# A change to a kernel

A Trainium2 kernel in raw Bass. Each change is traced through the code before it is run; then its result is given, and at the end why.

## The inputs

From the reference program:

~~~python
D_MODEL = 2048
BATCH = 1
SEQ = 256
DEPTH = 1
CHUNK = 64
N_META = 16
Q_BLOCK = 128
EPS = 1e-6
D_SSM = D_MODEL // 2
SSM_GROUP = 16
N_SSM_GROUPS = D_SSM // SSM_GROUP
SSM_STATE = 64
DT_MIN = 1e-3
DT_MAX = 1e-1
MLA_HEADS = 8
QK_NOPE = 128
QK_ROPE = 64
V_HEAD = 128
Q_LORA = 512
KV_LORA = 256
D_ATTN = MLA_HEADS * V_HEAD
ROPE_BASE = 10000.0
D_MIX = D_SSM + D_ATTN
D_IN = D_SSM + Q_LORA + KV_LORA + QK_ROPE
D_FF = 5504
CONV_W = 3
_first_inputs = first_inputs
_narrow_inputs = first_inputs
DEPTH_2 = 2
HEAD_DIM = 128
N_MIXERS = 4
HEADS_PER_MIXER = D_MODEL // HEAD_DIM // N_MIXERS
GROUP_WIDTH = HEADS_PER_MIXER * HEAD_DIM
MIX_WIDTH = N_MIXERS * GROUP_WIDTH
ROPE_THETA = 500000.0
ROPE_FRACTION = 4
NSA_KV_WIDTH = HEAD_DIM
NSA_CMP_BLOCK = 32
NSA_CMP_STRIDE = 16
NSA_CMP_HIDDEN = 256
NSA_SLC_BLOCK = 64
NSA_TOPK = 16
NSA_LOCAL_BLOCKS = 2
NSA_WINDOW = 512
DIFF_QK_DIM = HEAD_DIM // 2
D_FF_2 = 5632
CONV_WIDTH = 3
NEG_INF = -1e30
FORCE_SCORE = 1e9
def setup_inputs(seed=0):
    out = dict(first_inputs(seed))
    for name, value in second_inputs(seed + 1).items():
        if name != "x":
            out[name + "_2"] = value
    return out
def setup_inputs(seed=0):
    import zlib
    import numpy as np
    out = dict(_drawn_inputs(seed))
    spreads = {}
    factors = {'lam_re': 3.229,
     'norm_mix_pre_2': 8.0,
     'norm_mix_post_2': 8.0,
     'norm_mlp_pre_2': 8.0,
     'norm_mlp_post_2': 8.0,
     'nsa_pe_k_2': 8.0,
     'nsa_pe_v_2': 8.0,
     'nsa_cmp_k1_2': 8.0,
     'nsa_cmp_k2_2': 8.0,
     'nsa_cmp_v1_2': 8.0,
     'nsa_cmp_v2_2': 7.11,
     'fox_forget_bias_2': 8.0,
     'diff_lambda_2': 8.0,
     'diff_norm_2': 64.0,
     'mlp_conv_b_2': 28.234}
    for name, (base, spread) in spreads.items():
        noise = np.random.default_rng([zlib.crc32(name.encode()), seed]).standard_normal(out[name].shape)
        drawn = base * np.exp(spread * noise) if base else spread * noise
        out[name] = jnp.asarray(drawn.astype(out[name].dtype))
    for name, factor in factors.items():
        out[name] = (out[name] * factor).astype(out[name].dtype)
    return out
~~~

## The kernel

This version passes the check below. Parts that the changes do not touch are left out, as marked.

~~~python
import math
from contextlib import ExitStack
import concourse.bass as bass
import numpy as np
from concourse import mybir
F32 = mybir.dt.float32
F32R = mybir.dt.float32r
ALU = mybir.AluOpType
ACT = mybir.ActivationFunctionType
P = 128
D = 2048
DC = D // P
TILE = 2048
RAW = 4
EPS = 1e-6
NEG = -1e30
META, SEQ = 16, 256
# ... lines 18 to 27 left out
T2 = SEQ
FF2 = 5632
PASSES2 = (16, 14, 14)
# ... lines 31 to 36 left out
N1 = sum(TILES1.values()) + 2 * sum(PASSES1) + DC * len(PASSES1)
TILES2 = dict(a=11, cmp=9, b=12, c=12, d=12, w_out=16)
N2 = sum(TILES2.values()) + 2 * sum(PASSES2) + DC * len(PASSES2)
# ... lines 40 to 46 left out
V2 = {}
_at = 0
for _name, _n in (("mix_pre", 16), ("mix_post", 16), ("mlp_pre", 16), ("mlp_post", 16), ("diff_norm", 1),
                  ("pe_k", 32), ("pe_v", 32), ("conv0", 88), ("conv1", 88), ("conv2", 88), ("conv_b", 88),
                  ("forget", 4), ("lam", 4), ("lam_init", 1), ("one_less_init", 1)):
    V2[_name] = _at
# ... lines 53 to 74 left out
class Tile:
# ... lines 76 to 79 left out
    def slot(self, ahead=0):
        return (self.r + ahead) % RAW
# ... lines 82 to 84 left out
    at = first
# ... lines 86 to 97 left out
class Builder:
    def __init__(self, nc, ctx):
        self.nc, self.ctx = nc, ctx
        self.base = 16512
# ... lines 102 to 105 left out
    def at(self, name, shape, offset, dtype=F32):
        self.serial += 1
        return self.nc.alloc_sbuf_tensor_at(f"{name}_{self.serial}", shape, dtype, offset=self.base + offset)
R_RAW = 0
R_WHI = R_RAW + RAW * TILE * 4
R_X = R_WHI + RAW * TILE * 4
CH = T1 * 4
R_XN = R_X + 16 * CH
R_F = R_XN + 32 * CH
R_Y = R_F + 32 * CH
R_C = R_Y + 16 * CH
R_C_SIZE = NC2 * 4 + 64
R_V = R_C + (R_C_SIZE + 31) // 32 * 32
R_S = R_V + (max(NV1, NV2) * 4 + 31) // 32 * 32
R_END = 212800
def build(nc, ins, outs, dbg=None, upto=None):
    ctx = ExitStack()
    with ctx:
        b = Builder(nc, ctx)
        assert R_S + 24000 < R_END, (R_S, R_END)
# ... lines 126 to 129 left out
        w_used = sem("w_used")
        bank_free = sem("bank_free")
        stream_sems = [*w_loaded, w_hi, w_lo, w_used, bank_free]
# ... lines 133 to 137 left out
        G = [ctx.enter_context(nc.psum_tensor(f"gemm{s}", [P, 512], F32)) for s in range(RAW)]
        A = [ctx.enter_context(nc.psum_tensor(f"att{s}", [P, 512], F32)) for s in range(4)]
        stream = ins["stream"]
        class Phase:
            def __init__(self, name):
                self.name = name
            def __enter__(self):
                self.ctx = ExitStack()
                self.sems = []
                self.block = self.ctx.enter_context(nc.Block())
                return self
            def sem(self, name):
                s = nc.alloc_semaphore(f"{self.name}_{name}")
                self.sems.append(s)
                return s
            def __exit__(self, *a):
# ... lines 154 to 158 left out
                b.old_sems = self.sems
# ... lines 160 to 163 left out
        def sp_loads(sp, limit, base, total):
            last = min(limit, total)
            if last <= b.issued:
                return
            def load(t):
                if t.r >= RAW:
                    sp.wait_ge(w_used, t.n - (RAW - 1))
                row = base + t.n
                sp.dma_start(raw[:, t.slot(), :], stream[bass.ds(row, 1) if not isinstance(row, int) else slice(row, row + 1)]
                             .rearrange("o p n -> (o p) n")).then_inc(w_loaded[t.slot()], 16)
# ... lines 174 to 176 left out
        def split_hi(act, t, ahead):
            act.wait_ge(w_loaded[t.slot(ahead)], t.loaded(ahead))
            if t.r + ahead >= RAW:
                act.wait_ge(w_used, t.n + (ahead - RAW + 1))
            act.copy(whi[:, t.slot(ahead), :], raw[:, t.slot(ahead), :]).then_inc(w_hi, 1)
        def split_lo(dve, t, ahead):
            dve.wait_ge(w_hi, t.n + (ahead + 1))
            dve.tensor_tensor(wlo[:, t.slot(ahead), :], raw[:, t.slot(ahead), :],
                              whi[:, t.slot(ahead), :].bitcast(F32), ALU.subtract).then_inc(w_lo, 1)
        def product(pe, out, left, right, nk, start=True, stop=True):
            for k in range(nk):
# ... lines 188 to 190 left out
                m = pe.matmul(out, ll, rh, start=False, stop=(stop and k == nk - 1))
            return m
        def weights(t, lo, n):
            return whi[:, t.slot(), lo:lo + n], wlo[:, t.slot(), lo:lo + n]
        def gemm(name, n0, n1, base, total, pe_tile, evac, act_tile=None, sems=(), flat=False, table=None, pe_end=None, act_end=None):
            with Phase(name) as ph:
                S = {k: ph.sem(k) for k in sems}
                tail = 4 if n1 + 2 > total else 0
                head = n1 - n0 if flat else max(0, RAW - n0)
                @ph.block.sync
                def _(sp):
                    clear_old(sp)
                    sp_loads(sp, n1 + RAW, base, total)
                @ph.block.scalar
                def _(act):
# ... lines 206 to 208 left out
                    def step(t):
                        if table and (t.r - n0) % 4 == 0:
                            act.activation(unused[:, :], eps[:, :], table)
                        if t.r + 2 < total:
                            split_hi(act, t, 2)
                        if act_tile:
                            act_tile(act, t, S)
# ... lines 216 to 219 left out
                def _(dve):
# ... lines 221 to 223 left out
                    def step(t):
                        if t.r + 2 < total:
                            split_lo(dve, t, 2)
                        dve.wait_ge(w_used, t.n + 1)
                        m = evac(dve, t, S)
                        if m is None:
                            dve.sem_inc(bank_free, 1)
                        else:
                            m.then_inc(bank_free, 1)
                    tiles(dve, n0, n1, step, head, tail)
                @ph.block.tensor
                def _(pe):
                    def step(t):
                        pe.wait_ge(w_lo, t.n + 1)
                        if t.r >= RAW:
                            pe.wait_ge(bank_free, t.n - (RAW - 1))
                        pe_tile(pe, t, S).then_inc(w_used, 1)
# ... lines 241 to 246 stand in the diff
                               lambda k: (xh[:, k, :], xl[:, k, :]), nk)
            return pe_tile
        def rms_norm(name, src, gains, chunks, T, dim, hi=None, lo=None, out=None, add=None, scratch=R_S, setup=None):
            with Phase(name) as ph:
                sq = b.at("sq", [P, 4, T], scratch)
                tmp = b.at("normed", [P, 4, T], scratch + 4 * CH)
                std = b.at("std", [P, T], scratch + 8 * CH)
                rstd = b.at("rstd", [P, T], scratch + 9 * CH)
                ready = ph.sem("ready")
                squared = ph.sem("squared")
                summed = ph.sem("summed")
                rooted = ph.sem("rooted")
                inverted = ph.sem("inverted")
                scaled = ph.sem("scaled")
                high = ph.sem("high")
                low = ph.sem("low")
                low_dve = ph.sem("low_dve")
                by_dve = lambda c: c % 4 == 1
                by_pool = lambda c: sum(1 for i in range(c + 1) if not by_dve(i))
                def finish(eng, c, dve_turn):
# ... lines 267 to 271 left out
                    elif add:
                        eng.wait_ge(scaled, c + 1)
                        m = eng.tensor_tensor(add(c), add(c), tmp[:, c % 4, :], ALU.add)
# ... lines 275 to 283 left out
                def _(act):
# ... lines 285 to 291 left out
                    act.activation(std[:, :], A[0][:, 0:T], ACT.Sqrt, bias=eps[:, 0:1], scale=1.0 / dim).then_inc(rooted, 1)
                    if hi:
                        for c in range(chunks):
                            act.wait_ge(scaled, c + 1)
                            act.activation(hi(c), tmp[:, c % 4, :], ACT.Copy).then_inc(high, 1)
                @ph.block.tensor
                def _(pe):
                    for c in range(chunks):
                        pe.wait_ge(squared, c + 1)
                        pe.matmul(A[0][:, 0:T], cst("ones", 128), sq[:, c % 4, :], start=(c == 0),
# ... lines 302 to 307 left out
                def _(dve):
# ... lines 309 to 313 left out
                    for c in range(chunks):
                        if (hi or add) and c >= 4:
# ... lines 316 to 319 left out
                        dst = tmp[:, c % 4, :] if (hi or add) else out(c)
# ... lines 321 to 326 left out
        def attention(name, units, n_groups, take_out, at):
            with Phase(name) as ph:
                Sm = b.at("masked", [P, 2, T1], at)
                Pr = b.at("probs", [P, 3, T1], at + 2 * CH)
                PT = b.at("probs_t", [P, 2, 3 * 128], at + 5 * CH)
                dg = b.at("diag", [P, 2, 128], at + 5 * CH + 3072)
                st = b.at("stats", [P, 4, 4], at + 5 * CH + 3072 + 1024)
# ... lines 334 to 340 left out
                copied = ph.sem("copied")
# ... lines 342 to 355 left out
                def _(pe):
                    def scores(u):
# ... lines 358 to 361 left out
                        for j, (l, r, c0) in enumerate(prs):
                            m = pe.matmul(A[u % 2][0:x["nq"], c0:c0 + r.shape[-1]], l, r, start=(j == 0),
                                          stop=(j == len(prs) - 1), skip_group_check=True)
                        m.then_inc(scored, 1)
                    def turn(u):
                        x = units[u]
                        pe.wait_ge(diag, u + 1)
                        if u >= 2:
                            pe.wait_ge(copied, u - 1)
# ... lines 371 to 374 left out
                    def value(u):
                        x = units[u]
                        pe.wait_ge(copied, u + 1)
# ... lines 378 to 381 left out
                        for j, (k0, kn) in enumerate(x["keys"]):
                            m = pe.matmul(G[g % 2][:, 0:x["nq"]], x["values"][j], PT[0:kn, u % 2, j * 128:j * 128 + x["nq"]],
                                          start=(x["first"] and j == 0), stop=(x["last"] and j == nkt - 1))
                        m.then_inc(valued, 1)
                    for s in range(U + 3):
# ... lines 387 to 390 left out
                        if s >= 3:
                            value(s - 3)
                @ph.block.vector
                def _(dve):
                    def mask(u):
                        x = units[u]
                        nq, nk = x["nq"], x["nk"]
# ... lines 398 to 400 left out
                        dve.tensor_tensor_reduce(Sm[0:nq, u % 2, 0:nk], A[u % 2][0:nq, 0:nk], x["mask"], 1.0, -3e38,
                                                 ALU.add, ALU.max, st[0:nq, 0, u % 4:u % 4 + 1]).then_inc(masked, 1)
# ... lines 403 to 420 left out
                    def out(u):
                        g = units[u]["group"]
                        if u == ends[g]:
                            take_out["dve"](dve, g, G[g % 2], units[u], taken_hi, valued, u + 1).then_inc(taken, 1)
# ... lines 425 to 432 left out
                def _(act):
                    for s in range(U + 4):
                        if s < U:
                            x = units[s]
                            nq, nk = x["nq"], x["nk"]
# ... lines 438 to 440 left out
                            act.activation(Pr[0:nq, s % 3, 0:nk], Sm[0:nq, s % 2, 0:nk], ACT.Exp,
                                           bias=st[0:nq, 1, s % 4:s % 4 + 1],
                                           accum_out=st[0:nq, 2, s % 4:s % 4 + 1]).then_inc(expd, 1)
                        if 2 <= s < U + 2:
# ... lines 445 to 457 left out
                            for q, (kn, c, w) in enumerate(todo):
                                m = act.activation(PT[0:kn, u % 2, c:c + w], A[2 + u % 2][0:kn, c:c + w], ACT.Copy)
                            m.then_inc(copied, 1)
                        if s >= 4:
                            u = s - 4
                            g = units[u]["group"]
                            if u == ends[g] and take_out.get("act"):
                                take_out["act"](act, g, G[g % 2], units[u], valued, u + 1).then_inc(taken_hi, 1)
        def rope(name, chunks, T, rot, cos, sin, at, dests=None):
            with Phase(name) as ph:
                t0 = b.at("rope_a", [P, 2, T], at)
                t1 = b.at("rope_b", [P, 2, T], at + 2 * CH)
# ... lines 470 to 478 left out
                def _(pe):
                    for c, x in enumerate(chunks):
                        if c >= 2:
                            pe.wait_ge(by_sin, c - 1)
                        pe.matmul(A[c % 2][:, 0:T], rot, x, start=True, stop=True).then_inc(swapped, 1)
# ... lines 484 to 490 left out
                def _(dve):
                    for c, x in enumerate(chunks):
# ... lines 493 to 495 left out
                        dve.tensor_tensor(t1[:, c % 2, :], A[c % 2][:, 0:T], sin, ALU.mult).then_inc(by_sin, 1)
                        dve.wait_ge(by_sin, c + 1)
                        dve.wait_ge(by_cos, c + 1)
                        dve.tensor_tensor(dests_[c], t0[:, c % 2, :], t1[:, c % 2, :], ALU.add).then_inc(added, 1)
# ... lines 500 to 508 left out
        xT = b.at("xT", [P, DC, T1], R_X)
        xh = b.at("xh", [P, DC, T1], R_XN, F32R)
        xl = b.at("xl", [P, DC, T1], R_XN + 16 * CH, F32R)
# ... lines 512 to 518 left out
        R_LAT = R_S + 3 * 4096
        R_ATT1 = R_LAT + CH
        base = 0
        total = N1
        def load1(sp, ready):
            for k, (dst, src) in enumerate(((xT[:, :, :], ins["hT"].rearrange("p (c t) -> p c t", c=DC)),
                                            (c1[:, :], ins["const1"]), (v1[:, :], ins["vec1"]))):
                sp.dma_start(dst, src).then_inc(ready, 16)
            sp_loads(sp, RAW, base, total)
# ... lines 528 to 532 left out
        rms_norm("norm_mix", lambda c: xT[:, c, :], g1("mix"), DC, T1, D, hi=lambda c: xh[:, c, :],
                 lo=lambda c: xl[:, c, :], setup=load1)
        if upto == "norm1":
            dump([(dbg[0], xh[:, :, :].bitcast(F32)), (dbg[1], xl[:, :, :].bitcast(F32))])
# ... lines 537 to 540 left out
        def to_chunk(dst, T, scale=None):
            def evac(dve, t, S):
                return dve.tensor_scalar(dst(t.i), G[t.slot()][:, 0:T], 1.0 if scale is None else scale, None, ALU.mult)
            return evac
        def chunk_of(buf):
            return lambda i: buf[:, i, :] if isinstance(i, int) else buf[:, bass.ds(i, 1), :].rearrange("p o t -> p (o t)")
# ... lines 547 to 568 left out
        def lowrank(name, n0, count, nk, lat_hi, lat_lo, take, values=False):
            windows = (0, 128, T1 - 128)
            jobs = 6 if values else 16 // nk
            with Phase(name) as ph:
# ... lines 573 to 583 left out
                def _(dve):
                    for i in range(count):
# ... lines 586 to 589 left out
                        dve.sem_inc(bank_free, 1)
                        split_lo(dve, Tile(n0 + i, 0, n0), 2)
                @ph.block.tensor
                def _(pe):
                    for i in range(count):
# ... lines 595 to 610 left out
                        pe.sem_inc(w_used, 1)
# ... lines 612 to 626 left out
        for h in range(HEADS1):
            half = slice(64 * (h % 2), 64 * (h % 2) + 64)
            for i, (q0, nq) in enumerate(QT1):
                nk = KEYS1[i]
# ... lines 631 to 649 left out
        cnt = b.at("turns", [P, 2, STEPS * 32], R_XN + 26624 + 2304)
        BT = b.at("b_turned", [P, 2, 8, 128], R_S)
        Cw = b.at("c_weights", [P, 3, 1024], R_S + 8192)
        rot = b.at("rotations", [P, 2, STEPS, 32], R_S + 20480)
        mag = b.at("magnitude", [P, 32], R_S + 20480 + 2304)
        assert R_S + 20480 + 2304 + 128 < R_END - 64
        with Phase("s5_setup") as ph:
# ... lines 657 to 683 left out
            def _(act):
# ... lines 685 to 691 left out
                for k in range(4):
                    act.wait_ge(turned, 4 * k + 4)
                    act.activation(BT[:, k // 2, 4 * (k % 2):4 * (k % 2) + 4, :].rearrange("p c n -> p (c n)"), A[k][:, :],
                                   ACT.Copy).then_inc(bt_done, 1)
# ... lines 696 to 704 left out
            def _(dve):
# ... lines 706 to 717 left out
                link(dve.tensor_scalar(cnt[:, 0, :], ang[:, 0, :], 1 / TWO_PI, 0.25, ALU.mult, ALU.add))
                link(dve.tensor_scalar(cnt[:, 1, :], ang[:, 1, :], 1 / TWO_PI, None, ALU.mult))
                link(dve.tensor_scalar(cnt[:, :, :], cnt[:, :, :], MAGIC, None, ALU.add))
                link(dve.tensor_scalar(cnt[:, :, :], cnt[:, :, :], -MAGIC, None, ALU.add))
                for part in (PI1, PI2, PI3):
                    link(dve.scalar_tensor_tensor(out=ang[:, :, :], in0=cnt[:, :, :], scalar=-part, in1=ang[:, :, :],
                                                  op0=ALU.mult, op1=ALU.add))
                link(dve.tensor_scalar(ang[:, 0, :], ang[:, 0, :], math.pi / 2, None, ALU.add))
# ... lines 726 to 732 left out
                dve.tensor_scalar(LBR, LBR, -1.0, None, ALU.add)
                link(dve.tensor_tensor(DEN, DEN, T_A, ALU.add))
# ... lines 735 to 739 left out
                dve.tensor_tensor(FR, FR, T_A, ALU.add)
# ... lines 741 to 750 left out
                dve.tensor_tensor(bbar[:, 1, :], bbar[:, 1, :], bt_[:, 1, :], ALU.add).then_inc(bbar_done, 1)
        tab = b.at("rotation_table", [P, 2, 16, T1], R_F)
        tmp_c = b.at("table_tmp_c", [P, 16, 144], R_XN)
        tmp_s = b.at("table_tmp_s", [P, 16, 144], R_XN + 9216)
        rotated = b.at("rotated", [P, 2, 2, T1], R_XN)
        part_ = b.at("rotate_tmp", [P, 2, 4, T1], R_XN + 4 * CH)
        scanned = b.at("scanned", [P, 2, 2, T1], R_XN + 12 * CH)
        prod = b.at("products", [P, 2, 4, T1], R_XN + 16 * CH)
        def s5_table(half):
            with Phase(f"s5_table{half}") as ph:
# ... lines 761 to 765 left out
                turn = lambda a, j, w: rot[:, a, j, 16 * half:16 * half + 16].unsqueeze(2).to_broadcast([P, 16, w])
# ... lines 767 to 782 left out
                def _(pool):
                    build_part(pool, 1, sin_to, cos_to, sin_part, tmp_s, 1, 0, ALU.add)
        def s5_main(half):
            with Phase(f"s5_main{half}") as ph:
# ... lines 787 to 794 left out
                banks = [*A, G[2], G[3]]
# ... lines 796 to 801 left out
                def _(pe):
                    def feed(q):
                        c, j = divmod(16 * half + q, 4)
# ... lines 805 to 810 left out
                    def readout(q):
                        gq = 16 * half + q
# ... lines 813 to 816 left out
                        for k, w in enumerate((0, 1, 2, 2)):
                            m = pe.matmul(G[c % 2][32 * j:32 * j + 32, 0:T1], Cw[:, w, 32 * gq:32 * gq + 32],
# ... lines 819 to 837 left out
                def _(dve):
# ... lines 839 to 846 left out
                    def rotate(q):
# ... lines 848 to 850 left out
                        dve.tensor_tensor(rotated[:, q % 2, 0, :], part_[:, q % 2, 0, :], part_[:, q % 2, 1, :], ALU.add)
                        dve.tensor_tensor(rotated[:, q % 2, 1, :], part_[:, q % 2, 2, :], part_[:, q % 2, 3, :],
                                          ALU.subtract).then_inc(turned, 1)
                    def scan_(q):
# ... lines 855 to 857 left out
                        r = mag[:, 16 * half + q:16 * half + q + 1].to_broadcast([P, T1])
                        for part in range(2):
                            dve.tensor_tensor_scan(scanned[:, q % 2, part, :], r, rotated[:, q % 2, part, :], 0.0,
                                                   ALU.mult, ALU.add).then_inc(scan, 1)
                    def take(q):
                        c = (16 * half + q) // 4
                        dve.wait_ge(read, q + 1)
                        dve.scalar_tensor_tensor(out=u1[:, c, :], in0=u1[:, c, :], scalar=g1("d_skip")(c),
                                                 in1=G[c % 2][:, 0:T1], op0=ALU.mult, op1=ALU.add).then_inc(taken, 1)
# ... lines 867 to 877 left out
        for half in range(2):
            s5_table(half)
            s5_main(half)
# ... lines 881 to 883 left out
        gh = b.at("g_hi", [P, 8, T1], R_XN, F32R)
        gl = b.at("g_lo", [P, 8, T1], R_XN + 8 * CH, F32R)
        with Phase("gelu1") as ph:
# ... lines 887 to 892 left out
            def _(act):
                for c in range(8):
                    act.activation(u1[:, c, :], u1[:, c, :], ACT.Gelu_apprx_tanh).then_inc(made, 1)
                for c in range(8):
                    act.wait_ge(made, c + 1)
                    act.activation(gh[:, c, :], u1[:, c, :], ACT.Copy).then_inc(high, 1)
# ... lines 899 to 903 left out
        gate = b.at("gate", [P, 2, 2, T1], R_S)
        def glu_tile(pe, t, S):
            for e in range(2):
                bank = (G, A)[e][t.slot()]
                m = product(pe, bank[:, 0:T1], lambda k: weights(t, k * 256 + e * P, P),
                            lambda k: (gh[:, k, :], gl[:, k, :]), 8)
            return m
        def glu_act(act, t, S):
            act.wait_ge(w_used, t.n + 1)
            if t.i >= 2:
                act.wait_ge(bank_free, t.n - 1)
            for e in range(2):
                c = 2 * t.i + e
                m = act.activation(gate[:, t.i % 2, e, :], (G, A)[e][t.slot()][:, 0:T1], ACT.Sigmoid,
# ... lines 918 to 925 left out
        gemm("w_glu", n, n + 4, base, total, glu_tile, glu_evac, glu_act, sems=("gated",))
        n += 4
        fh1 = b.at("f_hi", [P, 16, T1], R_F, F32R)
        fl1 = b.at("f_lo", [P, 16, T1], R_F + 16 * CH, F32R)
        for k, gname in enumerate(("ssm", "attn")):
            rms_norm(f"norm_{gname}", lambda c: u1[:, 8 * k + c, :], g1(gname), 8, T1, 1024,
                     hi=lambda c: fh1[:, 8 * k + c, :], lo=lambda c: fl1[:, 8 * k + c, :])
        if upto == "mix":
            dump([(dbg[0], fh1[:, :, :].bitcast(F32))])
            return
        def add_chunk(buf_of, T):
            def evac(dve, t, S):
                return dve.tensor_tensor(buf_of(t.i), buf_of(t.i), G[t.slot()][:, 0:T], ALU.add)
            return evac
        x_of = chunk_of(xT)
        gemm("w_out1", n, n + 16, base, total, full_tile(fh1, fl1, T1), add_chunk(x_of, T1))
        n += 16
        rms_norm("norm_ffn1", x_of, g1("ffn"), DC, T1, D, hi=lambda c: xh[:, c, :], lo=lambda c: xl[:, c, :])
        def feed_forward(name, n, passes, T, xh, xl, fh, fl, vec, vmap, both, silu, down_evac, base, total):
            cv = b.at("conv", [P, 2, T], R_S)
# ... lines 946 to 951 stand in the diff
                col = lambda key, k: (vec[:, vmap[key] + k:vmap[key] + k + 1] if isinstance(k, int)
# ... lines 953 to 959 stand in the diff
                                             op0=ALU.mult, op1=ALU.add).then_inc(S["conv"], 1)
                    dve.wait_ge(S["conv"], done + 2)
                    return dve.scalar_tensor_tensor(out=dst[:, 2:T], in0=u[:, 0:T - 2], scalar=col("conv0", k),
                                                    in1=dst[:, 2:T], op0=ALU.mult, op1=ALU.add)
                def evac(dve, t, S, off=off):
                    odd = (t.r - n) % 2
                    jr = (t.r - n) // 2
                    j = jr + 2 * t.g if not isinstance(t.g, int) or t.g else jr
                    if not odd:
                        return convolve(dve, t, cg[:, jr % 2, :], j + off, S, j * steps)
                    if both:
                        convolve(dve, t, cv[:, jr % 2, :], j + (off + F), S, j * 4 + 2).then_inc(S["value"], 1)
                        dve.wait_ge(S["value"], j + 1)
                        val = cv[:, jr % 2, :]
                    else:
                        val = G[t.slot()][:, 0:T]
                    dve.wait_ge(S["acted"], j + 1)
                    dve.tensor_tensor(hid[:, jr % 2, :], ac[:, jr % 2, :], val, ALU.mult).then_inc(S["hid"], 1)
                    dve.wait_ge(S["hid"], j + 1)
                    f_hi, f_lo = chunk_of(fh)(j), chunk_of(fl)(j)
                    dve.tensor_scalar(f_hi, hid[:, jr % 2, :], 1.0, None, ALU.mult).then_inc(S["fhi"], 1)
# ... lines 981 to 995 stand in the diff
        n = feed_forward("ffn1", n, PASSES1, T1, xh, xl, fh1, fl1, v1, V1, False, True, lambda p: add_chunk(x_of, T1), base, total)
        assert n == N1, (n, N1)
        if upto == "ffn1":
            dump([(dbg[0], xT[:, :, :])])
            return
        rms_norm("norm_final", x_of, g1("final"), DC, T1, D, out=x_of)
        if upto == "block1":
            dump([(dbg[0], xT[:, :, :])])
            return
        c2 = b.at("const2", [P, NC2], R_C)
        v2 = b.at("vec2", [P, NV2], R_V)
# ... lines 1007 to 1016 stand in the diff
        k4 = b.at("k4", [P, 4, T2], R_Y + K4)
        v4 = b.at("v4", [P, 2, 512], R_Y + 2 * K4)
        qr = b.at("q_turned", [P, 4, T2], R_Y + 3 * K4)
        kvc = b.at("kv_compress", [P, 2, T1], R_Y + 2 * K4)
        kvs = b.at("kv_rest", [P, 4, T2], R_Y + K4)
        R_FREE = R_S + 10240
        small = b.at("small", [P, 2, 16], R_FREE)
        gates = b.at("gates", [P, 2, 12], R_FREE + 128)
        flog = b.at("log_forget", [P, 4, 8], R_FREE + 256)
        lamb = b.at("lambda", [P, 16], R_FREE + 384)
        kcmp = b.at("k_cmp", [P, CMPW], R_FREE + 512)
        vcmp = b.at("v_cmp", [CMPW, 128], R_FREE + 640)
        tb = b.at("blocks", [P, 512], R_FREE + 1280)
        hidg = b.at("cmp_hidden", [CMPW, 2, 256], R_FREE + 1280)
        BW = 512 + 7 * CMPW
        tbh = b.at("blocks_hi", [P, 2, BW], R_FREE + 1280 + 2048, F32R)
        tbl = b.at("blocks_lo", [P, 2, BW], R_FREE + 1280 + 2048 + 5120, F32R)
# ... lines 1034 to 1036 left out
        upright = b.at("upright", [P, 2, T2], R_S)
        def g2(name):
            return lambda c: v2[:, V2[name] + c:V2[name] + c + 1]
        def flush(sems):
            with nc.Block() as blk:
                @blk.sync
                def _(sp):
                    for s in [*b.old_sems, *sems]:
# ... lines 1045 to 1048 left out
        def layer(l, base, stop=None):
            total = N2
            b.issued = 0
            def load2(sp, ready):
                row = bass.ds(l, 1) if not isinstance(l, int) else slice(l, l + 1)
                sp.dma_start(v2[:, :], ins["vec2"][row].rearrange("o p n -> (o p) n")).then_inc(ready, 16)
                sp.dma_start(c2[:, :], ins["const2"]).then_inc(ready, 16)
                sp_loads(sp, RAW, base, total)
            load2.count = 32
            rms_norm("mix_pre", X, g2("mix_pre"), DC, T2, D, hi=lambda c: xh2[:, c, :], lo=lambda c: xl2[:, c, :],
                     setup=load2)
            n = 0
            def turning(first, jobs):
                def lay_down(dve, t, S):
# ... lines 1063 to 1065 left out
                    return dve.tensor_copy(upright[:, k % 2, :], G[t.slot()][:, 0:T2])
                def turn(pe, k, n_of, S):
                    rows = jobs[k][1]
                    pe.wait_ge(bank_free, n_of + 1)
                    if k >= 2:
                        pe.wait_ge(S["copied"], k - 1)
# ... lines 1072 to 1075 left out
                def copy_out(act, k, S):
                    dst, rows = jobs[k]
                    act.wait_ge(S["turned"], k + 1)
                    act.copy(dst, A[k % 2][:, 0:2 * rows].rearrange("p (a d) -> p a d", a=2)).then_inc(S["copied"], 1)
                return lay_down, turn, copy_out
            full = full_tile(xh2, xl2, T2)
# ... lines 1082 to 1087 left out
            def a_evac(dve, t, S):
                bank = G[t.slot()]
                if t.i < 4:
                    return dve.tensor_scalar(q4[:, t.i, :], bank[:, 0:T2], SCALE2, None, ALU.mult)
                if t.i < 6:
                    return dve.tensor_copy(kvc[:, t.i - 4, 0:T2], bank[:, 0:T2])
                if t.i < 8:
                    return dve.tensor_copy(kvs[:, t.i - 6, :], bank[:, 0:T2])
# ... lines 1096 to 1099 left out
            gemm_flat("a_proj", n, n + 11, base, total, a_pe, a_evac, a_act, sems=("turned", "copied"),
                      pe_end=lambda pe, S: turn_s(pe, 2, n + 10, S), act_end=lambda act, S: copy_s(act, 2, S))
            n += 11
            with Phase("blocks") as ph:
# ... lines 1104 to 1110 left out
                fl_ = ph.sem("fl")
# ... lines 1112 to 1129 left out
                def _(dve):
                    dve.memset(kvc[:, :, T2:T1], 0.0).then_inc(padded, 1)
# ... lines 1132 to 1136 left out
                    for a, pe_name in enumerate(("pe_k", "pe_v")):
# ... lines 1138 to 1141 left out
                        posn = v2[:, V2[pe_name]:V2[pe_name] + 32].unsqueeze(2).to_broadcast([P, 32, CMPW])
                        dve.tensor_tensor(tb[:, :].rearrange("p (j c) -> p j c", j=32), win, posn, ALU.add).then_inc(summed, 1)
# ... lines 1144 to 1149 left out
                    dve.tensor_tensor(v_(f0), small[:, :, 12:16],
                                      v2[:, V2["forget"]:V2["forget"] + 4].unsqueeze(1).to_broadcast([P, 2, 4]), ALU.add).then_inc(fx, 1)
# ... lines 1152 to 1156 left out
                    dve.tensor_tensor(f0, f1, f2, ALU.add)
                    lam = v2[:, V2["lam"]:V2["lam"] + 4].rearrange("p (a e) -> p a e", a=2)
# ... lines 1159 to 1162 left out
                    dve.tensor_tensor(lamb[:, 5:6], lamb[:, 4:5], v2[:, V2["lam_init"]:V2["lam_init"] + 1], ALU.subtract)
            def c_pe(pe, t, S):
# ... lines 1165 to 1171 left out
                if t.i < 8:
                    a, m = divmod(t.i, 4)
                    window = lambda j: slice((8 * m + j) * CMPW, (8 * m + j) * CMPW + P)
                    return product(pe, A[a][:, 0:256], lambda j: (tbh[:, a, window(j)], tbl[:, a, window(j)]),
                                   lambda j: weights(t, j * 256, 256), 8, start=(m == 0), stop=(m == 3))
                pe.wait_ge(S["hidden_lo"], 2)
                bank = G[t.slot()]
                product(pe, bank[:, 0:CMPW], lambda hc: weights(t, hc * 256, P),
                        lambda hc: (hidh[:, hc, 0:CMPW], hidl[:, hc, 0:CMPW]), 2)
                return product(pe, bank[:, 128:256], lambda hc: (hidh[:, 2 + hc, :], hidl[:, 2 + hc, :]),
                               lambda hc: weights(t, hc * 256 + P, P), 2)
            def c_act(act, t, S):
                if t.i in (3, 7):
                    a = t.i // 4
                    act.wait_ge(w_used, t.n + 1)
                    act.activation(hidg[:, a, :], A[a][0:CMPW, 0:256], ACT.Gelu_apprx_tanh).then_inc(S["hidden"], 1)
            def c_evac(dve, t, S):
# ... lines 1189 to 1196 left out
                if t.i == 8:
                    dve.tensor_copy(kcmp[:, :], G[t.slot()][:, 0:CMPW])
                    return dve.tensor_copy(vcmp[:, :], G[t.slot()][0:CMPW, 128:256])
            gemm_flat("a_cmp", n, n + 9, base, total, c_pe, c_evac, c_act, sems=("hidden", "hidden_t", "hidden_hi", "hidden_lo"))
            n += 9
            rope("a_rope", [q4[:, c, :] for c in range(4)] + [kvs[:, 0, :], kvs[:, 1, :]], T2, cst("rot_h", 128),
                 cst("cos_h", T2), cst("sin_h", T2), R_S, dests=[qr[:, c, :] for c in range(4)] + [kvs[:, 0, :], kvs[:, 1, :]])
            def into_parts(mixer):
                def act_(act, g, bank, u, valued, v):
                    act.wait_ge(valued, v)
                    return act.activation(fh2[:, 4 * mixer + u["h"], u["q0"]:u["q0"] + P], bank[:, 0:P], ACT.Copy)
                def dve_(dve, g, bank, u, taken_hi, valued, v):
                    dve.wait_ge(taken_hi, g + 1)
                    at = (slice(None), 4 * mixer + u["h"], slice(u["q0"], u["q0"] + P))
                    return dve.tensor_tensor(fl2[at], bank[:, 0:P], fh2[at].bitcast(F32), ALU.subtract)
# ... lines 1212 to 1215 left out
            for h in range(4):
                for i in range(2):
                    q = slice(i * P, (i + 1) * P)
                    nk = (i + 1) * P
                    common = dict(nq=P, h=h, q0=i * P, group=2 * h + i)
                    units.append(dict(scores=[(q4[:, h, q], kcmp[:, :], 0)], nk=CMPW,
# ... lines 1222 to 1224 left out
                    for j in range(2):
                        vals = kvs[:, 2 + j, :].rearrange("p (a d) -> p a d", a=2)
                        units.append(dict(scores=[(qr[:, h, q], kvs[:, j, 0:nk], 0)], nk=nk, mask=causal(i),
# ... lines 1228 to 1230 left out
            attention("a_attn", units, 8, into_parts(0), R_S)
# ... lines 1232 to 1234 left out
            def qkv(name, n, scale):
                def pe_tile(pe, t, S):
                    if t.i >= 9:
                        turn_v(pe, t.i - 9, t.n - 1, S)
                    return full(pe, t, S)
                def evac(dve, t, S):
                    bank = G[t.slot()]
                    if t.i < 4:
                        return dve.tensor_scalar(q4[:, t.i, :], bank[:, 0:T2], scale, None, ALU.mult)
                    if t.i < 8:
                        return dve.tensor_copy(k4[:, t.i - 4, :], bank[:, 0:T2])
                    return lay_v(dve, t, S)
                def act_tile(act, t, S):
                    if t.i >= 9:
                        copy_v(act, t.i - 9, S)
                gemm_flat(name, n, n + 12, base, total, pe_tile, evac, act_tile, sems=("turned", "copied"),
# ... lines 1251 to 1257 left out
            for h in range(4):
                for i in range(2):
                    q = slice(i * P, (i + 1) * P)
                    nk = (i + 1) * P
                    scores = [(q4[:, h, q], k4[:, h, 0:nk], 0)]
                    for k in range(i + 1):
                        scores.append((flog[:, 0, 4 * k + h:4 * k + h + 1].to_broadcast([P, P]),
                                       cst("tri_le", 256)[:, 0:nk - k * P], k * P))
                    units.append(dict(scores=scores, nq=P, nk=nk, mask=causal(i), keys=key_tiles(i),
                                      values=[v4[:, k, h * P:(h + 1) * P] for k in range(i + 1)], factor=None,
                                      group=len(units), first=True, last=True, h=h, q0=i * P))
            attention("c_attn", units, 8, into_parts(2), R_S)
            qkv("d_proj", n, SCALE_DIFF)
            n += 12
            rope("d_rope", [q4[:, c, :] for c in range(4)] + [k4[:, c, :] for c in range(4)], T2, cst("rot_d", 128),
                 cst("cos_d", T2), cst("sin_d", T2), R_S)
            units = []
            for h in range(4):
                for i in range(2):
                    nk = (i + 1) * P
                    for j in range(2):
                        half = slice(64 * j, 64 * j + 64)
                        units.append(dict(scores=[(q4[half, h, i * P:(i + 1) * P], k4[half, h, 0:nk], 0)], nq=P, nk=nk,
# ... lines 1281 to 1287 left out
            attention("d_attn", units, 8, dict(dve=out_d), R_S)
            with Phase("d_norm") as ph:
# ... lines 1290 to 1298 left out
                def _(act):
# ... lines 1300 to 1302 left out
                        act.activation(sq[:, 512 * k:512 * k + 512], A[k][:, :], ACT.Sqrt, bias=eps[:, 0:1],
                                       scale=1.0 / 128).then_inc(rooted, 1)
                    act.wait_ge(chain, 3)
                    act.activation(fh2[:, o12, :], qr[:, :, :], ACT.Copy).then_inc(high, 1)
                @ph.block.tensor
                def _(pe):
                    pe.wait_ge(squared, 1)
                    for k in range(2):
                        pe.matmul(A[k][:, :], cst("ones", 128), sq[:, 512 * k:512 * k + 512], start=True, stop=True).then_inc(summed, 1)
                @ph.block.vector
                def _(dve):
                    dve.tensor_tensor(gain, g2("diff_norm")(0), v2[:, V2["one_less_init"]:V2["one_less_init"] + 1],
                                      ALU.mult).then_inc(chain, 1)
                    dve.wait_ge(rooted, 2)
                    dve.reciprocal(sq, sq).then_inc(chain, 1)
                    dve.wait_ge(chain, 2)
                    dve.scalar_tensor_tensor(out=od, in0=od, scalar=gain, in1=sq, op0=ALU.mult, op1=ALU.mult).then_inc(chain, 1)
                    dve.wait_ge(high, 1)
# ... lines 1321 to 1326 stand in the diff
            n += 16
            rms_norm("mix_post", lambda c: y2[:, c, :], g2("mix_post"), DC, T2, D, add=X)
# ... lines 1329 to 1336 stand in the diff
            return gemm(*a, **k, flat=True)
        def stick(name, into):
            W = 384
            with Phase(name) as ph:
                B0 = R_S
                ab = b.at("abs_z", [P, 2, W], B0)
                sp_ = b.at("softplus", [P, 2, W], B0 + 3072)
                zm = b.at("z_masked", [P, 2, W], B0 + 6144)
                scored, absd, logd, plus, masked, zmd, summed, arg, weighed, valued, high, taken = (
                    ph.sem(k) for k in ("scored", "absd", "logd", "plus", "masked", "zmd", "summed", "arg", "weighed",
                                        "valued", "high", "taken"))
                H = 4
                @ph.block.sync
                def _(sp):
                    clear_old(sp)
                @ph.block.tensor
                def _(pe):
                    def scores(h):
# ... lines 1355 to 1358 left out
                        pe.matmul(bank[:, 256:W], k4[:, h, P:T2], q4[:, h, P:T2], start=True, stop=True).then_inc(scored, 1)
                    def sums(h):
# ... lines 1361 to 1365 left out
                        pe.matmul(bank[:, 0:256], cst("tri_ge", P), s[:, 0:256], start=True, stop=False, skip_group_check=True)
                        pe.matmul(bank[:, 128:256], cst("ones", P), s[:, 256:W], start=False, stop=True, skip_group_check=True)
                        pe.matmul(bank[:, 256:W], cst("tri_ge", P), s[:, 256:W], start=True, stop=True).then_inc(summed, 1)
                    def value(h):
# ... lines 1370 to 1372 left out
                        bank = G[h % 2]
                        pe.matmul(bank[:, 0:256], v4[:, 0, h * P:(h + 1) * P], zm[:, h % 2, 0:256], start=True, stop=False,
                                  skip_group_check=True)
                        pe.matmul(bank[:, 128:256], v4[:, 1, h * P:(h + 1) * P], zm[:, h % 2, 256:W], start=False, stop=True,
                                  skip_group_check=True).then_inc(valued, 1)
                    scores(0)
                    for h in range(H):
# ... lines 1380 to 1382 left out
                        value(h)
                @ph.block.scalar
                def _(act):
# ... lines 1386 to 1396 left out
                    def weigh(h):
# ... lines 1398 to 1400 left out
                        act.activation(fh2[:, 4 * into + h, :], G[h % 2][:, 0:T2], ACT.Copy).then_inc(high, 1)
# ... lines 1402 to 1407 left out
                def _(dve):
                    def soft(h):
# ... lines 1410 to 1414 left out
                        dve.scalar_tensor_tensor(out=s, in0=z, scalar=0.0, in1=ab[:, h % 2, :], op0=ALU.max, op1=ALU.add).then_inc(plus, 1)
# ... lines 1416 to 1419 left out
                        dve.tensor_tensor(zm[:, h % 2, :], z, cst("past_neg", W), ALU.add).then_inc(zmd, 1)
                    def finish(h):
# ... lines 1422 to 1425 left out
                        dve.tensor_tensor(fl2[:, 4 * into + h, :], G[h % 2][:, 0:T2], fh2[:, 4 * into + h, :].bitcast(F32),
# ... lines 1427 to 1437 left out
        else:
            stop = upto
            layer(0, N1, stop)
            if stop == "a":
                dump([(dbg[0], fh2[:, 0:4, :].bitcast(F32))])
            elif stop == "mixers":
                dump([(dbg[0], fh2[:, :, :].bitcast(F32))])
# ... lines 1445 to 1459 left out
def _cols(w, first, count, width=P, nk=DC):
    rows = [k * P for k in range(nk)]
    return [_pack(w, rows, slice(first + width * c, first + width * (c + 1))) for c in range(count)]
def _ffn(up, down, half, passes):
    out, off = [], 0
    for np_ in passes:
        for j in range(off, off + np_):
            out += _cols(up, j * P, 1) + _cols(up, half + j * P, 1)
        for c in range(DC):
            out.append(_pack(down, [(off + k) * P for k in range(np_)], slice(c * P, c * P + P)))
        off += np_
    return out
def _vec(a):
    return a.reshape(-1, P).T
def lay_out(x):
# ... lines 1475 to 1477 left out
    first += [_pack(np.concatenate([w[:, 1792:1856]] * 2, axis=1), [k * P for k in range(DC)], slice(0, P))]
# ... lines 1479 to 1489 left out
    for l in range(LAYERS):
# ... lines 1491 to 1501 left out
        for at in (1292, 2828, 4368):
            t += _cols(w, at, 12)
        t += _cols(x["w_out_2"][l], 0, 16)
        t += _ffn(x["mlp_w_up_2"][l], x["mlp_w_down_2"][l], FF2, PASSES2)
# ... lines 1506 to 1509 left out
    out = {"stream": stream, "hT": np.ascontiguousarray(h.T.reshape(DC, P, T1).transpose(1, 0, 2)).reshape(P, DC * T1)}
# ... lines 1511 to 1514 left out
    s5 = [x[k][0].reshape(PAIRS, P).T for k in ("lam_re", "lam_im")]
    s5.append(np.repeat(x["log_dt"][0].reshape(PAIRS, 2), 64, axis=1).T)
# ... lines 1517 to 1524 left out
    for l in range(LAYERS):
        v = [_vec(x[f"norm_{k}_2"][l]) for k in ("mix_pre", "mix_post", "mlp_pre", "mlp_post")]
        v.append(_vec(x["diff_norm_2"][l]))
        v += [x[f"nsa_pe_{k}_2"][l].T for k in "kv"]
# ... lines 1529 to 1531 left out
        lam[0:64] = x["diff_lambda_2"][l].T
# ... lines 1533 to 1540 left out
def _swap(block, half):
    r = np.zeros((P, P), np.float32)
    for b0 in range(0, P, block):
        for i in range(half):
            r[b0 + i + half, b0 + i] = -1.0
            r[b0 + i, b0 + i + half] = 1.0
    return r
def _tables(positions, inv, block):
    ang = (positions[:, None].astype(np.float32) * inv[None, :].astype(np.float32)).astype(np.float32)
    cos, sin = np.ones((P, len(positions)), np.float32), np.zeros((P, len(positions)), np.float32)
    half = len(inv)
    for b0 in range(0, P, block):
        for k in (0, half):
            cos[b0 + k:b0 + k + half] = np.cos(ang).T
            sin[b0 + k:b0 + k + half] = np.sin(ang).T
    return cos, sin
def constants():
# ... lines 1558 to 1564 left out
    for (q0, nq), nk in list(zip(QT1, KEYS1))[:2]:
        m = np.zeros((P, nk), f)
        m[:nq] = np.where(chunk[None, :nk] <= chunk[q0:q0 + nq, None], 0, NEG)
# ... lines 1568 to 1570 left out
    pos = np.arange(T2)
# ... lines 1572 to 1589 left out
_SHAPES = dict(stream=(N1 + LAYERS * N2, P, TILE), hT=(P, DC * T1), vec1=(P, NV1), s5=(P, 96 + 4096),
               vec2=(LAYERS, P, NV2), const1=(P, NC1), const2=(P, NC2))
def kernel(**inputs):
# ... lines 1593 to 1601 left out
    out = nc.dram_tensor("out_0_dram", (P, DC, T2), F32, kind="ExternalOutput").ap()
# ... lines 1603 to 1605 left out
    return got.transpose(2, 1, 0).reshape(1, T2, D)
~~~

## The check

Each version is built for the chip and then run in the instruction-level simulator with its race detector on. The run must end, and the outputs must be finite and agree with the reference within bounds. A version can fail by a data race, a semaphore race, a deadlock, NaN or inf, wrong values, a read of memory that it has not written, or a refusal by the build. The simulator fills memory that was never written with NaN and refuses most reads of bytes that still belong to an earlier tile.

## Change 1, to the kernel above

~~~diff
--- before.py
+++ after.py
@@ -241,6 +241,15 @@
                     tiles(pe, n0, n1, step, head, tail)
                     if pe_end:
                         pe_end(pe, S)
+        def pair_tile(pair, T, nk=DC):
+            def pe_tile(pe, t, S):
+                both = G[t.slot()][:, :].rearrange("p (a t) -> p a t", a=2)
+                for k in range(nk):
+                    wh, wl = weights(t, k * P, P)
+                    pe.matmul(both, wh, pair[:, :, k, :], start=(k == 0), stop=False, skip_group_check=True)
+                    m = pe.matmul(G[t.slot()][:, 0:T], wl, pair[:, 0, k, :], start=False, stop=(k == nk - 1), skip_group_check=True)
+                return m
+            return pe_tile
         def full_tile(xh, xl, T, nk=DC):
             def pe_tile(pe, t, S):
                 return product(pe, G[t.slot()][:, 0:T], lambda k: weights(t, k * P, P),
@@ -946,6 +955,7 @@
             cg = b.at("conv_gate", [P, 2, T], R_S + 2 * CH)
             ac = b.at("acted", [P, 2, T], R_S + 4 * CH)
             hid = b.at("hidden", [P, 2, T], R_S + 6 * CH)
+            whole = b.at("u_whole", [P, 2, T], R_S + 8 * CH) if both else None
             F = sum(passes)
             off = 0
             for p, np_ in enumerate(passes):
@@ -953,7 +963,13 @@
                                       else vec[:, bass.ds(k + vmap[key], 1)])
                 steps = 4 if both else 2
                 def convolve(dve, t, dst, k, S, done):
-                    u = G[t.slot()]
+                    if both:
+                        u = whole[:, (t.r - n) % 2, :]
+                        dve.wait_ge(S["copied"], t.i + 1)
+                        dve.tensor_tensor(u, G[t.slot()][:, 0:T], u, ALU.add).then_inc(S["whole"], 1)
+                        dve.wait_ge(S["whole"], t.i + 1)
+                    else:
+                        u = G[t.slot()]
                     dve.tensor_scalar(dst, u[:, 0:T], col("conv2", k), col("conv_b", k), ALU.mult, ALU.add).then_inc(S["conv"], 1)
                     dve.wait_ge(S["conv"], done + 1)
                     dve.scalar_tensor_tensor(out=dst[:, 1:T], in0=u[:, 0:T - 1], scalar=col("conv1", k), in1=dst[:, 1:T],
@@ -981,15 +997,21 @@
                     dve.wait_ge(S["fhi"], j + 1)
                     return dve.tensor_tensor(f_lo, hid[:, jr % 2, :], f_hi.bitcast(F32), ALU.subtract)
                 def act_tile(act, t, S):
+                    if both:
+                        act.wait_ge(w_used, t.n + 1)
+                        if t.r - n >= 2:
+                            act.wait_ge(bank_free, t.n - 1)
+                        act.activation(whole[:, (t.r - n) % 2, :], G[t.slot()][:, T:2 * T], ACT.Copy).then_inc(S["copied"], 1)
                     if (t.r - n) % 2 == 0:
                         return
                     jr = (t.r - n) // 2
                     act.wait_ge(bank_free, t.n)
                     act.activation(ac[:, jr % 2, :], cg[:, jr % 2, :], ACT.Silu if silu else ACT.Gelu_apprx_tanh).then_inc(S["acted"], 1)
-                gemm(f"{name}_up{p}", n, n + 2 * np_, base, total, full_tile(xh, xl, T), evac, act_tile,
-                     sems=("conv", "acted", "hid", "fhi", "value"), table=ACT.Silu if silu else ACT.Gelu_apprx_tanh)
+                gemm(f"{name}_up{p}", n, n + 2 * np_, base, total, pair_tile(xh, T) if both else full_tile(xh, xl, T), evac, act_tile,
+                     sems=("conv", "acted", "hid", "fhi", "value", "copied", "whole"), table=ACT.Silu if silu else ACT.Gelu_apprx_tanh)
                 n += 2 * np_
-                gemm(f"{name}_down{p}", n, n + DC, base, total, full_tile(fh, fl, T, np_), down_evac(p))
+                gemm(f"{name}_down{p}", n, n + DC, base, total, pair_tile(fp2, T, np_) if both else full_tile(fh, fl, T, np_), down_evac(p),
+                     sems=("half",) if both else ())
                 n += DC
                 off += np_
             return n
@@ -1007,10 +1029,9 @@
         cur.update(c=c2, map=C2)
         X = lambda i: (xT[:, i, META:T1] if isinstance(i, int)
                        else xT[:, bass.ds(i, 1), META:T1].rearrange("p o t -> p (o t)"))
-        xh2 = b.at("xh2", [P, DC, T2], R_XN, F32R)
-        xl2 = b.at("xl2", [P, DC, T2], R_XN + DC * T2 * 4, F32R)
-        fh2 = b.at("f_hi2", [P, DC, T2], R_F, F32R)
-        fl2 = b.at("f_lo2", [P, DC, T2], R_F + DC * T2 * 4, F32R)
+        xp2 = b.at("x_pair2", [P, 2, DC, T2], R_XN, F32R)
+        fp2 = b.at("f_pair2", [P, 2, DC, T2], R_F, F32R)
+        xh2, xl2, fh2, fl2 = xp2[:, 0, :, :], xp2[:, 1, :, :], fp2[:, 0, :, :], fp2[:, 1, :, :]
         y2 = b.at("y2", [P, DC, T2], R_Y)
         K4 = 4096
         q4 = b.at("q4", [P, 4, T2], R_Y)
@@ -1321,6 +1342,16 @@
                     dve.tensor_tensor(fl2[:, o12, :], qr[:, :, :], fh2[:, o12, :].bitcast(F32), ALU.subtract)
             if stop == "mixers":
                 return
+            def set_whole(dve, t, S):
+                y = chunk_of(y2)(t.i)
+                dve.tensor_copy(y, G[t.slot()][:, 0:T2]).then_inc(S["half"], 1)
+                dve.wait_ge(S["half"], t.i + 1)
+                return dve.tensor_tensor(y, y, G[t.slot()][:, T2:2 * T2], ALU.add)
+            def add_whole(dve, t, S):
+                y = chunk_of(y2)(t.i)
+                dve.tensor_tensor(y, y, G[t.slot()][:, 0:T2], ALU.add).then_inc(S["half"], 1)
+                dve.wait_ge(S["half"], t.i + 1)
+                return dve.tensor_tensor(y, y, G[t.slot()][:, T2:2 * T2], ALU.add)
             def set_chunk(dve, t, S):
                 return dve.tensor_scalar(chunk_of(y2)(t.i), G[t.slot()][:, 0:T2], 1.0, None, ALU.mult)
             gemm("w_out2", n, n + 16, base, total, full_tile(fh2, fl2, T2), set_chunk)
@@ -1329,8 +1360,8 @@
             if stop == "xa":
                 return
             rms_norm("mlp_pre", X, g2("mlp_pre"), DC, T2, D, hi=lambda c: xh2[:, c, :], lo=lambda c: xl2[:, c, :])
-            n = feed_forward("ffn2", n, PASSES2, T2, xh2, xl2, fh2, fl2, v2, V2, True, False,
-                             lambda p: set_chunk if p == 0 else add_chunk(chunk_of(y2), T2), base, total)
+            n = feed_forward("ffn2", n, PASSES2, T2, xp2, None, fh2, fl2, v2, V2, True, False,
+                             lambda p: set_whole if p == 0 else add_whole, base, total)
             assert n == N2, (n, N2)
             rms_norm("mlp_post", lambda c: y2[:, c, :], g2("mlp_post"), DC, T2, D, add=X)
         def gemm_flat(*a, **k):
~~~

### Trace

1. Hunks in order.
 - `pair_tile` is new: 512-column matmuls into `G[t.slot()]`, one rhs holding both the high and low halves.
 - `whole`, [P,2,T] at `R_S + 8 * CH`, is new.
 - `convolve`, when `both`, waits `copied`, adds into `whole` in place and increments `whole`.
 - `act_tile`, when `both`, copies columns T:2T of the bank into `whole`.
 - The up and down gemms take `pair_tile` and the new semaphores.
 - `xh2/xl2/fh2/fl2` become slices of `xp2` and `fp2`.
 - `set_whole` and `add_whole` evacuate the down product in two DVE steps.
 - The ffn2 call passes `xp2`.

2. `pair_tile`: is the shape legal and the sum right? `both` is [P,2,256], 512 fp32, one 2 KiB bank. The rhs `pair[:, :, k, :]` is [P,2,256], steps DC*256 and 1, with partitions in dim 0 only. At k=0 the first matmul has start=True over all 512 columns. The Trainium skill's PSUM page says such a matmul clears the bank's bits, then overwrites and sets them, so the following `wl` matmul adds onto columns 0:256. At the end 0:256 holds wh·xh + wl·xh and 256:512 holds wh·xl. These are the three expected products. Columns 256:512 never get stop=True. That page says the last flag has no observable effect, and `skip_group_check=True` is given; `stick` leaves columns 0:128 of its bank in the same state.

3. Names and space. `fp2` is evaluated inside `feed_forward` only when `both`; ffn1 passes False, and `fp2` exists by the ffn2 call. `xp2` is 2*16*256*4 = 32768 bytes, equal to the two old buffers, with `xh2` and `xl2` at the old offsets; `fp2` likewise. `chunk_of(fh)(j)` and `fl2[at]` index a 3-D view, and views are indexed again elsewhere (`cst(...)[:, 0:nk - k * P]`, `dst[:, 2:T]`).

4. `whole` with T=256 takes 2048 bytes at 8*CH. The three neighbours sit at 2, 4 and 6 CH, each 2048 bytes with T=256, below 2*CH since T1 exceeds T2. It lies inside the `rms_norm` scratch span (10*CH), and its end may touch `small` and its neighbours at R_S+10240. Those serve the mixer phases, already finished at ffn2, and are refilled in the next layer's phases.

5. Who writes `whole` before DVE reads it? ACT copies, then increments `copied`; DVE runs `dve.wait_ge(S["copied"], t.i + 1)`. Tile 0 needs 1, tile 5 needs 6, tile 31 needs 32, one increment per tile. The add has one PSUM and one SBUF input. `dve.wait_ge(S["whole"], t.i + 1)` orders the same-engine read after it. ACT and DVE do not read the bank together, because the same `copied` wait separates them, and PE rewrites the slot only after `bank_free`.

6. Deadlock? ACT at tile m waits for `w_used` m+1 and for at most the evacuation of tile m-1. DVE at m needs ACT's copy of m and, for odd m, `acted`. ACT's `split_hi` for m+2 precedes `act_tile`. No cycle appears.

7. Down evacuations: `set_whole` copies, increments `half`, waits t.i+1, then adds. `add_whole` does the same. The returned instruction carries `bank_free`, after both bank reads on an in-order engine.

8. Who keeps ACT from overwriting `whole[:, s]` while DVE still reads it for tile m-2? The guard is `if t.r - n >= 2: act.wait_ge(bank_free, t.n - 1)`. The branch is decided when the kernel is traced, so what is `t.r` in a rolled loop? The body of `tiles` is left out, but `slot` uses `t.r` alone and waits use `t.n`. Also `j = jr + 2 * t.g if not isinstance(t.g, int) or t.g else jr` adds two pairs per group to a `jr` formed from `t.r`. So `t.r` excludes the group, and a rolled body of four tiles has t.r - n = 0, 1, 2, 3 on every trip. For the up gemm n0 is at least 4, so `head = max(0, RAW - n0)` is 0, and the tail is 0 because the down tiles still follow. Pass 0 has 32 tiles, eight trips. The guard is then absent from body positions 0 and 1 on every trip, not only the first.

9. Position 0, second trip, tile m = n+4: `whole[:, 0]` was last read for tile n+2. ACT's previous tile n+3 is odd and ran `act.wait_ge(bank_free, t.n)` with t.n = n+3, meaning tile n+2 evacuated. That line closes position 0.

10. Position 1, second trip, tile m = n+5: `whole[:, 1]` was last read by the convolution of tile n+3, whose completion shows as `bank_free` n+4. ACT's latest `bank_free` wait is n+3. Its own wait for n+5 stands after the copy. Do other edges help?
 - `split_hi` waits `w_used`, which PE increments, and `w_loaded`, itself behind `w_used`.
 - The copy waits `w_used` n+6, so PE finished tile n+5. PE needed `bank_free` n+2 and `w_lo` n+6.
 - `w_lo` n+6 comes from `split_lo(dve, t, 2)` at DVE step n+3, issued before that step's `evac`, so it does not cover the convolution.
 - `acted` and `copied` run from ACT to DVE.
 Nothing orders the copy into `whole[:, 1]` after DVE's add and three convolution reads of tile n+3.

11. Does timing hide it? PE must run tiles n+4 and n+5 ahead, and bank room for four tiles allows that if DVE is late. In ordinary running DVE may be done first, so values could come out right, but the accesses stay unordered. Positions 2 and 3 have the guard: tile n+6 waits `bank_free` n+5, covering tile n+4.

12. Forecast: the arithmetic, space and semaphore counts hold. The first fault expected is the unordered pair on `whole[:, 1]` between ACT's copy at body position 1 of a later trip and DVE's convolution two tiles before. Wrong values would follow only on an unlucky schedule. The doubt left is the omitted loop body and whether this schedule exposes the race.

Verdict before the run: it fails with a data race (chance of passing: 21 in 100).

### Result

The version failed with a data race.

~~~text
RaceCondition: Single-core race (core 0)
WRITE(u_whole_145_14707) without proper synchronization with prior op READ(u_whole_145_14707) which is DVE instruction #1762, but this WRITE is only synchronized with DVE instructions through #1760.
Prior Instruction I-15014 : DVE TensorScalarPtr out=[dt.float32@conv_141_14703_set+256:[[512, 128], [1, 256]]] in=[dt.float32@u_whole_145_14707_set+256:[[512, 128], [1, 256]], dt.float32@vec2_84_8223_set:R[DVE_tmp_15019][[491, 128], [1, 1]], dt.float32@vec2_84_8223_set:R[DVE_tmp_15025][[491, 128], [1, 1]]] op0=AluOpType.mult reverse0=False op1=AluOpType.add reverse1=False apply_transpose=False is_tensor_scalar_addr=False is_scalar_tensor_tensor=False is_tensor_tensor_scan=False negate_second_output=False  update:S[ffn2_up0_conv]++1
Current Instruction I-14810 : ACT Activation wait:S[w_used]>=R[Activation_tmp_14807] out=[dt.float32@u_whole_145_14707_set+256:[[512, 128], [1, 256]]] in=[dt.float32@gemm1_set+256:[[512, 128], [1, 256]], 0, 1, 0] func=ActivationFunctionType.Copy  update:S[ffn2_up0_copied]++1
~~~

## Trying a fix

Steps 8 and 10 found this fault. I-14810 is the copy into `whole[:, 1]` (`u_whole` +256, from `gemm1`); I-15014, DVE #1762, is the `conv2` read left uncovered by #1760. Waiting for `bank_free` at `t.n - 1` in every body position supplies the missing order.

~~~diff
--- before.py
+++ after.py
@@ -1000,6 +1000,5 @@
                     if both:
                         act.wait_ge(w_used, t.n + 1)
-                        if t.r - n >= 2:
-                            act.wait_ge(bank_free, t.n - 1)
+                        act.wait_ge(bank_free, t.n - 1)
                         act.activation(whole[:, (t.r - n) % 2, :], G[t.slot()][:, T:2 * T], ACT.Copy).then_inc(S["copied"], 1)
                     if (t.r - n) % 2 == 0:
~~~

The wait now runs on every trip and covers the evacuation of tile m-2, hence its add and convolution reads. For the first two tiles the count was reached in an earlier phase, since `bank_free` is cumulative and `t.n` carries the offset. No cycle arises: tile m-2 needs only earlier ACT steps. The remaining risk is a fault in the later down passes or the next layer, which the stopped run may not have reached. Chance of passing: 87 in 100.

The patched version passed the check.

The run confirms that the unconditional wait clears the race and that nothing else in the check then fails; the patched version was not run on a chip. The patch cures the fault. At even tiles the preceding odd tile's `act.wait_ge(bank_free, t.n)` already gives the same count, and body position 3 already had the guard, so only body position 1 gains order. The pair products and the copy through `whole` stay; ACT gives up copying before the evacuation two tiles back.

## Why change 1 failed

In a buffer of two halves, every write that reuses a half must be ordered after the last read of that half, here by the writer's own wait or, as at body position 0, by an earlier one. A Python `if` is decided while the program is built, so in a rolled loop it holds for a body position on all trips, not for the first trip alone. Before the change the convolution read the PSUM bank itself, and PE's `bank_free` wait before reuse protected it. On a chip the engines are independent and synchronize only by semaphores, as the Trainium skill's architecture page says, so a late DVE could read overwritten bytes; not run.

The trace in hindsight. Steps 8 and 10 decided it and hold. They rest on the left-out body of `tiles`: the group-relative `t.r` was inferred from `j = jr + 2 * t.g`, and the message's register-held wait value on ACT agrees with a rolled loop. The passing patch bears this out: it changes only the body positions at which the `if` was false, and the read that the message names belongs to the same `ffn2_up0`, where the first trip's position 1 has no earlier reader of `whole[:, 1]`. The patched version settles for the simulator the doubts on `pair_tile`, space, deadlock and the down evacuations.

To carry over. When a wait is put under a Python condition in a loop that is rolled in groups, check whether the tested index restarts in each group; if so, the wait is absent on every trip from each body position at which the condition is false, and the accesses there must get their order from elsewhere.
